# A change to a kernel

A Trainium2 kernel in Tile for eight cores. Each change is traced through the code before it is run; then its result is given, and at the end why.

## The inputs

From the reference program:

~~~python
D_MODEL = 1024
BATCH = 1
SEQ = 1024
DEPTH = 1
N_META = 16
CHUNK = 128
PAD = CHUNK - N_META
HEAD_DIM = 64
SB_HEADS = 4
SB_W = SB_HEADS * HEAD_DIM
SSD_HEADS = 8
SSD_W = SSD_HEADS * HEAD_DIM
SSD_GROUPS = 2
SSD_STATE = 128
SSD_CONV = 4
SSD_CONV_DIM = SSD_W + 2 * SSD_GROUPS * SSD_STATE
HG_HEADS = 4
HG_DK = 64
HG_DV = 64
HG_W = HG_HEADS * HG_DV
D_MIX = SB_W + SSD_W + HG_W
D_FF = 4 * D_MODEL
EPS = 1e-6
TINY = 1e-30
IN_SIZES = (SB_W, SB_W, SB_W,
            SSD_W, SSD_W, SSD_GROUPS * SSD_STATE, SSD_GROUPS * SSD_STATE, SSD_HEADS,
            HG_HEADS * HG_DK, HG_HEADS * HG_DK, HG_W, HG_W)
D_IN = 3 * SB_W + 2 * SSD_W + 2 * SSD_GROUPS * SSD_STATE + SSD_HEADS + 2 * HG_HEADS * HG_DK + 2 * HG_W
kernel_name = 'hymba_sb_ssd_hgrn2_block'
_first_inputs = setup_float32
_narrow_inputs = setup_float32
~~~

The reference program's inputs, by name, type and shape, before any split over the cores:

~~~text
x: bfloat16 [1, 1024, 1024]
meta_tokens: bfloat16 [16, 1024]
hg_lb_logits: bfloat16 [1, 256]
norm_mix_w: bfloat16 [1, 1024]
w_in: bfloat16 [1, 1024, 3336]
sb_q_norm: bfloat16 [1, 64]
sb_k_norm: bfloat16 [1, 64]
sb_out_norm: bfloat16 [1, 4, 64]
ssd_conv_w: bfloat16 [1, 4, 1024]
ssd_conv_b: bfloat16 [1, 1024]
ssd_dt_bias: bfloat16 [1, 8]
ssd_A_log: bfloat16 [1, 8]
ssd_D: bfloat16 [1, 8]
ssd_norm_w: bfloat16 [1, 2, 256]
hg_out_norm: bfloat16 [1, 4, 64]
w_out: bfloat16 [1, 1024, 1024]
norm_mlp_w: bfloat16 [1, 1024]
w_up: bfloat16 [1, 1024, 4096]
w_down: bfloat16 [1, 4096, 1024]
~~~

## The kernel

This version passes the check below. Parts that the changes do not touch are left out, as marked.

~~~python
import ml_dtypes
import numpy as np
import concourse.bass as bass
from concourse import mybir
from concourse.replica_groups import get_cc_xor_peer_info
F32 = mybir.dt.float32
BF = mybir.dt.bfloat16
ACT = mybir.ActivationFunctionType
ALU = mybir.AluOpType
AX = mybir.AxisListType
GROUPS = [list(range(8))]
EPS = 1e-6
NEG = -1e30
NT = 147
OWN = 19
LOG_TINY = 69.07755278982137
NUP = 4
HG_LEVELS = [64, 32, 16, 8, 4, 2, 1]
LOG_EXP = "natural_log_exp_and_others"
EXP_TANH = "exp_and_others"
def input_shard_spec():
    return {}
def _head_table():
    i = np.arange(128)
    blk = (i[:, None] // 64 == i[None, :] // 64) / 64.0
    return np.concatenate([np.eye(128), blk, np.full((128, 128), 1.0 / 1024)], axis=1)
def _bf16_table():
    i = np.arange(128)
    later = (i[:, None] > i[None, :]).astype(np.float64)
    strict = np.where(i[:, None] < i[None, :], 0.0, NEG)
    neg = np.where(i[:, None] <= i[None, :], 0.0, NEG)
    hg = np.zeros((128, 6, 32))
    s = (i % 32)[:, None]
    t = np.arange(32)[None, :]
    for n, b in enumerate([16, 8, 4, 2, 1]):
        hg[:, n] = (s // (2 * b) == t // (2 * b)) & (s % (2 * b) < b) & (t % (2 * b) >= b)
    hg[:, 5] = s == t
    return dict(later=later, upto=1.0 - later, strict=strict, neg=neg, hg=hg.reshape(128, 192))
def _core_table():
    t = np.zeros((8, 32), np.float32)
    for c in range(8):
        for s in range(8):
            t[c, 2 + s] = 0.0 if s < c else NEG
            t[c, 10 + s] = 1.0 if s < c else 0.0
    return t
def _sel_table():
    t = np.zeros((8, 19, 19))
    for c in range(8):
        t[c] = np.eye(19)
        if c == 0:
            for j in range(3):
                t[0, 16 + j, 16 + j] = 0.0
                t[0, 13 + j, 16 + j] = 1.0
    return t.reshape(8 * 19, 19)
def kernel(tc, ins, outs):
    with tc.manual_schedule():
        _body(tc, ins, outs)
def _body(tc, ins, outs):
    nc = tc.nc
    out = outs[0]
    V, A, G, T, SY = nc.vector, nc.scalar, nc.gpsimd, nc.tensor, nc.sync
    with tc.sbuf_pool(name="sb", bufs=1) as sb, tc.psum_pool(name="ps", bufs=1) as pp:
        def maker(pool):
            def f(shape, dt, name):
                return pool.tile(shape, dt, name=name, tag=name)
            return f
        S = maker(sb)
        pe = tc.sbuf_pool(name="early", bufs=1)
        SE = maker(pe.__enter__())
        def P(shape, dt=F32):
            return pp.tile(shape, dt, name="bank", tag="bank", bufs=5)
        def X(shape, dt=F32):
            return pp.tile(shape, dt, name="aux", tag="aux", bufs=3)
        def dram(a, name):
            return nc.inline_tensor(a, name=name)
# ... lines 76 to 91 left out
        hgbuf = S([128, 3072], F32, "hgbuf")
        wqkv = hgbuf[:].bitcast(BF).rearrange("p (k n) -> p k n", k=8)
        def load_qkv(c0, ks):
            for k in ks:
                SY.dma_start(out=wqkv[:, k : k + 4, c0 : c0 + 256], in_=w_in[0, k * 128 : (k + 4) * 128, c0 : c0 + 256].rearrange("(k p) n -> p k n", p=128))
        ht = S([128, 384], BF, "ht")
        A.dma_start(out=ht[:], in_=head_d[:, :])
# ... lines 99 to 101 left out
        G.dma_start(out=nw[0:8, :], in_=ins["norm_mix_w"][0].rearrange("(t p) -> t p", p=128))
        G.dma_start(out=nw[8:16, :], in_=ins["norm_mlp_w"][0].rearrange("(t p) -> t p", p=128))
        x2 = SE([19, 1024], BF, "x2")
        G.dma_start(out=x2[0:16, :], in_=ins["meta_tokens"][:, :])
        small = SE([34, 128], BF, "small")
        G.dma_start(out=small[32:33, :].rearrange("o (a b) -> o a b", a=2), in_=ins["sb_q_norm"][:, :].unsqueeze(1).to_broadcast([1, 2, 64]))
        G.dma_start(out=small[33:34, :].rearrange("o (a b) -> o a b", a=2), in_=ins["sb_k_norm"][:, :].unsqueeze(1).to_broadcast([1, 2, 64]))
        G.dma_start(out=small[0:32, :], in_=ins["ssd_conv_w"][0].rearrange("j (t p) -> (j t) p", p=128))
        cb8 = SE([128, 128], BF, "cb8")
        V.memset(cb8[:], 0.0)
        G.dma_start(out=cb8[0:8, :], in_=ins["ssd_conv_b"][0].rearrange("(t p) -> t p", p=128))
        b8 = S([128, 24], BF, "b8")
        G.dma_start(out=b8[:, 0:8], in_=ins["ssd_dt_bias"][0:1, :].to_broadcast([128, 8]))
        G.dma_start(out=b8[:, 8:16], in_=ins["ssd_A_log"][0:1, :].to_broadcast([128, 8]))
        G.dma_start(out=b8[:, 16:24], in_=ins["ssd_D"][0:1, :].to_broadcast([128, 8]))
# ... lines 117 to 126 left out
        def load_w(t, c0, n, ks):
            for k in ks:
                SY.dma_start(out=t[:, k, :], in_=w_in[0, k * 128 : (k + 1) * 128, c0 : c0 + n])
        tf = S([128, f32cat.shape[1]], F32, "tf")
        tab = S([128, cat.shape[1]], BF, "tab")
        abuf = S([128, 8256], BF, "abuf")
# ... lines 133 to 153 left out
        nhg = S([128, 256], BF, "nhg")
# ... lines 155 to 157 left out
        def load_up(tile, g):
            for k in range(0, 8, 2):
                SY.dma_start(out=tile[:, k : k + 2, :], in_=ins["w_up"][0, k * 128 : (k + 2) * 128, g * 512 : (g + 1) * 512].rearrange("(k p) n -> p k n", p=128))
        wup = {}
# ... lines 162 to 166 left out
        def rsqrt(dst, src, scale):
            A.activation(dst, src, ACT.Ln, bias=eps[0 : src.shape[0], :], scale=scale)
            A.activation(dst, dst, ACT.Exp, scale=-0.5)
# ... lines 170 to 172 left out
        def warm(n):
            pz_ = P([128, 512])
            for _ in range(n):
                T.matmul(pz_[:], lhsT=zt[:, 0:128], rhs=zt, start=True, stop=True)
# ... lines 177 to 193 left out
        V.tensor_copy(out=nwc[:], in_=pt[:])
# ... lines 195 to 204 left out
        V.tensor_tensor(out=ym[:], in0=pxm[:], in1=nwc[:, 0:8].unsqueeze(2).to_broadcast([128, 8, 19]), op=ALU.mult)
# ... lines 206 to 226 left out
        rr = SE([128, 2, NT], F32, "rr")
        def proj_pass(ps, c0, lo_col, src, ts=(0, 1)):
            for t in ts:
                for k in range(8):
                    w = wqkv[:, k, c0 + t * 128 : c0 + (t + 1) * 128]
                    T.matmul(ps[:, t, :], lhsT=w, rhs=src[:, k, lo_col:NT], start=(k == 0 and t == 0 and src is xh), stop=(k == 7 and src is xl), skip_group_check=True)
        def scale_rows(ps, lo_col, name):
            n = NT - lo_col
            nrm = SE([128, 2, n], F32, "n" + name)
            V.tensor_tensor(out=nrm[:], in0=ps[:], in1=rbc[:, lo_col:NT].unsqueeze(1).to_broadcast([128, 2, n]), op=ALU.mult)
            sq = SE([128, 2, n], BF, "sq" + name)
            A.activation(sq[:], nrm[:], ACT.Square)
            return nrm, sq
        def head_rsqrt(sq, n):
            pss = P([128, 2, n])
            T.matmul(pss[:], lhsT=blk, rhs=sq[:], start=True, stop=True)
            r = rr[:, :, 0:n]
            rsqrt(r, pss[:], 1.0)
            return r
# ... lines 246 to 255 left out
        def norm_k(k):
            V.scalar_tensor_tensor(out=xn[:, k, OWN:NT], in0=pxo[k // 4][:, k % 4, :], scalar=nwc[:, k : k + 1], in1=rbc[:, OWN:NT], op0=ALU.mult, op1=ALU.mult)
# ... lines 258 to 260 left out
        V.tensor_copy(out=cols[:], in_=pt[:])
# ... lines 262 to 268 left out
        V.tensor_tensor(out=xn[:, :, 0:OWN], in0=ym[:], in1=rbc[:, 0:OWN].unsqueeze(1).to_broadcast([128, 8, OWN]), op=ALU.mult)
        V.scalar_tensor_tensor(out=nk[:], in0=nk[:], scalar=cols[:, 33:34], in1=rk, op0=ALU.mult, op1=ALU.mult)
        V.tensor_copy(out=mk[:, :, 0, :], in_=nk[:, :, OWN:NT])
        V.tensor_tensor(out=mk[:, :, 1, :], in0=nk[:, :, OWN:NT], in1=mk[:, :, 0, :], op=ALU.subtract)
        def row_proj(ps, w, c0, n, own=True):
            lo_t, hi_t = (OWN, NT) if own else (0, 128)
            for k in range(8):
                T.matmul(ps, lhsT=xn[:, k, lo_t:hi_t], rhs=w[:, k, c0 : c0 + n], start=(k == 0), stop=(k == 7))
        def make_diag(eng, ts):
            for t in ts:
                for j in range(4):
                    eng.tensor_scalar(out=diag[:, t, j, :], in0=ident, scalar1=cols[:, j * 8 + t : j * 8 + t + 1], scalar2=0.5, op0=ALU.mult, op1=ALU.mult)
# ... lines 281 to 284 left out
        V.tensor_copy(out=mine[:, 512:768], in_=pv[:])
# ... lines 286 to 296 left out
        V.tensor_scalar(out=qwc[:], in0=cols[:, 32:33], scalar1=0.125, scalar2=None, op0=ALU.mult)
        V.tensor_copy(out=km[:, :, 0, :], in_=nk[:, :, 0:16])
        V.tensor_tensor(out=km[:, :, 1, :], in0=nk[:, :, 0:16], in1=km[:, :, 0, :], op=ALU.subtract)
        V.tensor_scalar(out=cb8[:], in0=cb8[:], scalar1=0.5, scalar2=None, op0=ALU.mult)
# ... lines 301 to 304 left out
        V.scalar_tensor_tensor(out=nq[:], in0=nq[:], scalar=qwc[:], in1=rq, op0=ALU.mult, op1=ALU.mult)
        V.tensor_copy(out=qh[:], in_=nq[:])
        V.tensor_tensor(out=ql[:], in0=nq[:], in1=qh[:], op=ALU.subtract)
# ... lines 308 to 328 left out
        V.tensor_tensor(out=dtr[:, 0:8], in0=pdt[:, 0:8], in1=b8[:, 0:8], op=ALU.add)
        V.tensor_tensor(out=dtr[0:16, 8:16], in0=pdm[0:16, :], in1=b8[0:16, 0:8], op=ALU.add)
        dt2 = S([128, 16], F32, "dt2")
        V.tensor_scalar(out=dt2[:], in0=dtr[:], scalar1=40.0, scalar2=None, op0=ALU.min)
        nl = S([128, 2, NT], F32, "nl")
        V.tensor_scalar(out=nl[:], in0=pf[:], scalar1=-1.0, scalar2=40.0, op0=ALU.mult, op1=ALU.min)
        A.activation(dt2[:], dt2[:], ACT.Exp)
        A.activation(dt2[:], dt2[:], ACT.Ln, bias=1.0)
        A.activation(nl[:], nl[:], ACT.Exp)
        A.activation(nl[:], nl[:], ACT.Ln, bias=1.0)
        A.preload_act_table_set("softplus")
        graw = SE([128, 256], F32, "graw")
        V.tensor_copy(out=graw[:], in_=pg)
        vi = S([128, 256], BF, "vi")
        V.tensor_copy(out=vi[:], in_=pi)
        qraw = SE([128, 2, 128], F32, "qraw")
        V.tensor_copy(out=qraw[:], in_=pq[:])
        sp = S([128, 8, 512], BF, "sp")
        def z_pair(slots, out_aps, biases, n, diag_mask=False):
# ... lines 348 to 352 left out
            for si, kap in enumerate(slots):
                for hp in range(2):
                    for khl, qt in ((0, qh), (1, qh), (0, ql)):
                        for par, z in ((0, za), (1, zb)):
                            r0, r1 = par * 64, par * 64 + 64
                            first = khl == 0 and qt is qh and not diag_mask
                            T.matmul(z[:, si, hp, :], lhsT=kap[r0:r1, hp, khl, :], rhs=qt[r0:r1, hp, :], start=first, stop=(qt is ql), skip_group_check=diag_mask)
            for si in range(len(slots)):
                for par, z in ((0, za), (1, zb)):
                    kw = {} if biases[si] is None else dict(bias=biases[si])
                    A.activation(out_aps[si][:, par * 256 : par * 256 + 256].rearrange("p (a b) -> p a b", a=2), z[:, si], ACT.Softplus, **kw)
        ek = every[:, :, 0:512].rearrange("p r (a b c) -> p r a b c", a=2, b=2)
        def z_slots(s0, s1):
            z_pair([ek[:, s] for s in range(s0, s1)], [sp[:, s, :] for s in range(s0, s1)], [cc[:, 2 + s : 3 + s] for s in range(s0, s1)], 128)
        z_pair([mk], [sp[:, 7, :]], [None], 128, True)
        z_pair([km], [spm[0:16, :]], [None], 16)
        vim = S([16, 256], BF, "vim")
        A.activation(vim[:], pim[0:16, :], ACT.Copy)
        V.tensor_tensor(out=dt2[:], in0=dt2[:], in1=dtr[:], op=ALU.max)
        dt, dtm = dt2[:, 0:8], dt2[0:16, 8:16]
        pa = S([128, 8], F32, "pa")
        V.tensor_tensor(out=pa[:], in0=dt, in1=aneg[:], op=ALU.mult)
        pam = S([16, 8], F32, "pam")
        V.tensor_tensor(out=pam[:], in0=dtm, in1=aneg[0:16, :], op=ALU.mult)
        nah = S([128, 8], BF, "nah")
        V.tensor_scalar(out=nah[:], in0=pa[:], scalar1=-1.0, scalar2=None, op0=ALU.mult)
        nal = S([128, 8], BF, "nal")
        V.scalar_tensor_tensor(out=nal[:], in0=pa[:], scalar=-1.0, in1=nah[:], op0=ALU.mult, op1=ALU.subtract)
        V.scalar_tensor_tensor(out=nl[:], in0=pf[:], scalar=-1.0, in1=nl[:], op0=ALU.mult, op1=ALU.max)
        spf = S([128, 2, NT], F32, "spf")
        V.tensor_tensor(out=spf[:], in0=pf[:], in1=nl[:], op=ALU.add)
        kg = S([128, 2, NT], BF, "kg")
        G.tensor_scalar(out=nsb[:], in0=nsb[:], scalar1=-1.0, scalar2=None, op0=ALU.mult)
        G.tensor_scalar(out=nssd[:], in0=nssd[:], scalar1=0.5, scalar2=None, op0=ALU.mult)
        make_diag(G, (3,))
        qg = S([128, 2, 2, 128], BF, "qg")
        G.memset(qg[:], 0.0)
        dec = [S([128, 4, 128], F32, "dec%d" % g) for g in range(2)]
        def decay_matrix(g):
            sgm = X([128, 4, 128])
            T.matmul(sgm[:], lhsT=ident, rhs=neg.unsqueeze(1).to_broadcast([128, 4, 128]), start=True, stop=False, skip_group_check=True)
            for j in range(4):
                h = g * 4 + j
                for n_ in (nah, nal):
                    T.matmul(sgm[:, j, :], lhsT=n_[:, h : h + 1].to_broadcast([128, 128]), rhs=upto, start=False, stop=(n_ is nal and j == 3), skip_group_check=True)
            return sgm
        def decay_exp(g, sgm):
            for j in range(4):
                A.activation(dec[g][:, j, :], sgm[:, j, :], ACT.Exp, bias=acs[:, g * 4 + j : g * 4 + j + 1])
        pc = X([128, 32])
        sg0 = decay_matrix(0)
        z_slots(0, 2)
        sg1 = decay_matrix(1)
        tot_out = mine2f[:, 256:266]
        T.matmul(pc[:, 0:8], lhsT=triu, rhs=pa[:], start=True, stop=True)
        T.matmul(pc[:, 8:16], lhsT=onesf, rhs=pa[:], start=True, stop=True)
        T.matmul(pc[0:16, 16:24], lhsT=triu[0:16, 0:16], rhs=pam[:], start=True, stop=True)
        T.matmul(pc[0:16, 24:32], lhsT=onesf[0:16, 0:16], rhs=pam[:], start=True, stop=True)
        cn = S([128, 2, 128], F32, "cn")
        V.tensor_scalar(out=nl[:], in0=nl[:], scalar1=LOG_TINY, scalar2=None, op0=ALU.min)
        for t in range(2):
            V.tensor_tensor_scan(out=cn[:, t, :], data0=onesf, data1=nl[:, t, OWN:NT], initial=0.0, op0=ALU.mult, op1=ALU.add)
        cm = S([128, 2, 16], F32, "cm")
        for t in range(2):
            V.tensor_tensor_scan(out=cm[:, t, :], data0=onesf[:, 0:16], data1=nl[:, t, 0:16], initial=0.0, op0=ALU.mult, op1=ALU.add)
        acs = S([128, 16], F32, "acs")
        V.tensor_copy(out=acs[:], in_=pc[:, 0:16])
        acm = S([16, 16], F32, "acm")
        V.tensor_copy(out=acm[:], in_=pc[0:16, 16:32])
        wend = S([128, 8], F32, "wend")
        V.tensor_tensor(out=wend[:], in0=acs[:, 0:8], in1=acs[:, 8:16], op=ALU.subtract)
        wendm = S([16, 8], F32, "wendm")
        V.tensor_tensor(out=wendm[:], in0=acm[:, 0:8], in1=acm[:, 8:16], op=ALU.subtract)
        de = SE([128, 2, 144], F32, "de")
        V.tensor_tensor(out=de[:, :, 0:128], in0=cn[:, :, 127:128].to_broadcast([128, 2, 128]), in1=cn[:], op=ALU.subtract)
        V.tensor_tensor(out=de[:, :, 128:144], in0=cm[:, :, 15:16].to_broadcast([128, 2, 16]), in1=cm[:], op=ALU.subtract)
        G.tensor_copy(out=tot_out[:, 0:8], in_=acs[:, 8:16])
        G.tensor_copy(out=tot_out[:, 8:10], in_=cn[:, :, 127])
        dl = hgbuf[:, 0:2048].rearrange("p (a b) -> p a b", a=8)
        el = hgbuf[:, 2048:3072].bitcast(BF).rearrange("p (a b) -> p a b", a=8)
        cnf = cn[:].rearrange("p a b -> p (a b)")
        for n, b in enumerate(HG_LEVELS):
            cv = cnf.rearrange("p (m c) -> p m c", c=2 * b)
            dv = dl[:, n, :].rearrange("p (m c) -> p m c", c=2 * b)
# ... lines 437 to 440 left out
        V.tensor_copy(out=dl[:, 7, :], in_=cnf)
# ... lines 442 to 445 left out
        ee = SE([128, 2, 144], BF, "ee")
        A.activation(ee[:], de[:], ACT.Exp, scale=-1.0)
        A.activation(kg[:], spf[:], ACT.Exp, scale=-1.0)
        A.activation(wend[:], wend[:], ACT.Exp)
        A.activation(wendm[:], wendm[:], ACT.Exp)
        tq = SE([128, 2, 128], BF, "tq")[:]
        A.activation(tq, qraw[:], ACT.Tanh, scale=0.5)
        A.activation(el, dl, ACT.Exp, scale=-1.0)
        sg = S([128, 256], F32, "sg")
        A.activation(sg[:], graw[:], ACT.Tanh, scale=0.5)
        ea = S([128, 8], F32, "ea")
        A.activation(ea[:], acs[:, 0:8], ACT.Exp, scale=-1.0)
        ggs, ws = {}, {}
        order = [7, 6, 5, 4, 3, 2, 1, 0, 8]
        abf = abuf[:].bitcast(F32)
        def gexp(n):
            s = order[n]
            np_ = 16 if s == 8 else 128
            ggs[n] = abf[0:np_, (n % 4) * 512 : (n % 4 + 1) * 512]
            A.activation(ggs[n], spm[0:16, :] if s == 8 else sp[:, s, :], ACT.Exp, scale=-1.0)
        sz = S([128, 512], F32, "sz")
        groups = ((0, 3), (3, 6), (6, 8))
        pu = [P([128, t1 - t0, NT]) for t0, t1 in groups]
        for k in range(8):
            for (t0, t1), ps in zip(groups, pu):
                for t in range(t0, t1):
                    T.matmul(ps[:, t - t0, :], lhsT=wx[:, k, t * 128 : (t + 1) * 128], rhs=xn[:, k, :], start=(k == 0 and t == t0), stop=(k == 7), skip_group_check=True)
        decay_exp(0, sg0)
        decay_exp(1, sg1)
        for (t0, t1), ps in zip(groups[0:2], pu):
            V.tensor_copy(out=u[:, t0:t1, 3:150], in_=ps[:])
        A.activation(u[:, 6:8, 3:150], pu[2][:], ACT.Copy)
        ke = SE([128, 2, 144], BF, "ke")
        V.tensor_tensor(out=ke[:, :, 0:128], in0=ee[:, :, 0:128], in1=kg[:, :, OWN:NT], op=ALU.mult)
        V.tensor_tensor(out=ke[:, :, 128:144], in0=ee[:, :, 128:144], in1=kg[:, :, 0:16], op=ALU.mult)
        xbc = S([128, 8, NT], BF, "xbc")
        def conv_mm(t0, t1):
            ps = P([128, t1 - t0, NT])
            for t in range(t0, t1):
                T.matmul(ps[:, t - t0, :], lhsT=cb8[:], rhs=ident[:, t : t + 1].to_broadcast([128, NT]), start=True, stop=False)
                for j in range(4):
                    T.matmul(ps[:, t - t0, :], lhsT=diag[:, t, j, :], rhs=u[:, t, j : j + NT], start=False, stop=(j == 3))
            return ps
        def conv_act(ps, t0, t1):
            A.activation(th[:, t0:t1, :], ps[:], ACT.Tanh)
            V.scalar_tensor_tensor(out=xbc[:, t0:t1, :], in0=th[:, t0:t1, :], scalar=1.0, in1=ps[:], op0=ALU.add, op1=ALU.mult)
        pc0 = conv_mm(0, 3)
        conv_act(pc0, 0, 3)
        pc1 = conv_mm(3, 6)
        conv_act(pc1, 3, 6)
        pc2 = conv_mm(6, 8)
        ptr = P([128, 6, 128], BF)
        pke = P([128, 4, 128], BF)
        for t in range(2):
            T.transpose(pke[:, t, :], ke[:, t, 0:128], ident)
        for t in range(2):
            T.transpose(pke[0:16, 2 + t, :], ke[:, t, 128:144], ident)
        pz = P([128, 512])
        def z_step(k):
            T.matmul(pz[:], lhsT=xn[:, k, OWN:NT], rhs=wz[:, k, :], start=(k == 0), stop=(k == 7))
        z_step(0)
        z_step(1)
        for t in range(3):
            T.transpose(ptr[:, t, :], xbc[:, t, OWN:NT], ident)
        conv_act(pc2, 6, 8)
        ker = SE([128, 256], BF, "ker")
        A.activation(ker[:], pke[:, 0:2, :].rearrange("p a b -> p (a b)"), ACT.Copy)
        kerm = SE([16, 256], BF, "kerm")
        A.activation(kerm[:], pke[0:16, 2:4, :].rearrange("p a b -> p (a b)"), ACT.Copy)
        z_step(2)
        z_step(3)
        for t in range(3, 6):
            T.transpose(ptr[:, t, :], xbc[:, t, OWN:NT], ident)
        phs = P([128, 4, 64])
        for h in range(4):
            r0 = (h % 2) * 64
            T.matmul(phs[r0 : r0 + 64, h // 2, :], lhsT=ker[:, h * 64 : (h + 1) * 64], rhs=vi[:, h * 64 : (h + 1) * 64], start=True, stop=True)
        for h in range(4):
            r0 = (h % 2) * 64
            T.matmul(phs[r0 : r0 + 64, 2 + h // 2, :], lhsT=kerm[:, h * 64 : (h + 1) * 64], rhs=vim[:, h * 64 : (h + 1) * 64], start=True, stop=True)
        rows = S([128, 768], BF, "rows")
        V.tensor_copy(out=rows[:], in_=ptr[:].rearrange("p a b -> p (a b)"))
        A.activation(mine2[:, 544:672].rearrange("p (a b) -> p a b", a=2), phs[:, 0:2, :], ACT.Copy)
        hsm = S([128, 2, 64], F32, "hsm")
        A.activation(hsm[:], phs[:, 2:4, :], ACT.Copy)
        def hb(ap, n):
            return ap.unsqueeze(2).to_broadcast([n, 8, 64])
        def h3(ap):
            return ap.rearrange("p (h d) -> p h d", h=8)
# ... lines 535 to 537 left out
        V.tensor_tensor(out=wdt[:], in0=wend[:], in1=dt, op=ALU.mult)
        xwd = SE([128, 512], BF, "xwd")
        V.tensor_tensor(out=h3(xwd[:]), in0=h3(rows[:, 0:512]), in1=hb(wdt[:], 128), op=ALU.mult)
        pst = P([128, 512])
        for g in range(2):
            T.matmul(pst[:, g * 256 : (g + 1) * 256], lhsT=rows[:, 512 + g * 128 : 640 + g * 128], rhs=xwd[:, g * 256 : (g + 1) * 256], start=True, stop=True)
        gexp(0)
        A.activation(mine2[:, 0:512], pst[:], ACT.Copy)
        ptm = P([128, 6, 128], BF)
        for t in range(6):
            T.transpose(ptm[:, t, :], xbc[:, t, 0:128], ident)
        xdt = S([128, 512], BF, "xdt")
        G.tensor_tensor(out=h3(xdt[:]), in0=h3(rows[:, 0:512]), in1=hb(dt, 128), op=ALU.mult)
        A.activation(rowsm[0:16, :], ptm[0:16].rearrange("p a b -> p (a b)"), ACT.Copy)
        qs = S([128, 2, 128], BF, "qs")
        V.scalar_tensor_tensor(out=qs[:], in0=tq, scalar=1.0, in1=qraw[:], op0=ALU.add, op1=ALU.mult)
        V.tensor_tensor(out=wendm[:], in0=wendm[:], in1=dtm, op=ALU.mult)
        kq = abuf[:, 6144:7936].rearrange("p (a b) -> p a b", a=7)
        ko = abuf[:, 7936:8192]
        V.tensor_copy(out=ko.rearrange("p (a b) -> p a b", a=2), in_=kg[:, :, OWN:NT])
        qo = qs[:].rearrange("p a b -> p (a b)")
        def kq_level(n):
            b = HG_LEVELS[n]
            ev = el[:, n, :].rearrange("p (m c) -> p m c", c=2 * b)
            ov = kq[:, n, :].rearrange("p (m c) -> p m c", c=2 * b)
            kv = ko.rearrange("p (m c) -> p m c", c=2 * b)
            qv = qo.rearrange("p (m c) -> p m c", c=2 * b)
            V.tensor_tensor(out=ov[:, :, 0:b], in0=ev[:, :, 0:b], in1=kv[:, :, 0:b], op=ALU.mult)
            V.tensor_tensor(out=ov[:, :, b : 2 * b], in0=ev[:, :, b : 2 * b], in1=qv[:, :, b : 2 * b], op=ALU.mult)
        for n in range(7):
            kq_level(n)
        A.activation(sz[:], pz[:], ACT.Tanh, scale=0.5)
        V.scalar_tensor_tensor(out=sz[:], in0=sz[:], scalar=1.0, in1=pz[:], op0=ALU.add, op1=ALU.mult)
        V.tensor_copy(out=wup[1][0:1, 0, 0:1], in_=mine2[0:1, 0:1])
        for g in range(1, NUP):
            load_up(wup[g], g)
        every2f = S([128, 8, 336], F32, "every2")
        every2 = every2f[:].bitcast(BF)
        with tc.collective(replica_groups=GROUPS, shared_outs=[every2f[:]], sems=1) as co:
            (recv,) = co.sems
            co.remote_dma_broadcast_einops(every2f[:], mine2f[:], remote_sem=recv, repeat="R p f -> S p R f")
            sc0 = hgbuf[:, 1024:1280].bitcast(BF)
            G.memset(sc0, 0.0)
            G.tensor_tensor(out=h3(xwm[0:16, :]), in0=h3(rowsm[0:16, 0:512]), in1=hb(wendm[:], 16), op=ALU.mult)
            xD = S([128, 512], BF, "xD")
            G.tensor_tensor(out=h3(xD[:]), in0=h3(rows[:, 0:512]), in1=hb(b8[:, 16:24], 128), op=ALU.mult)
            co.wait_inc(recv, 16, acquire=[every2f[:]])
        osb = X([128, 4, 64])
        ev_ = every[:, :, 512:768]
        suf = [X([128, 256]) for _ in range(2)]
        eb = abuf[:, 4096:6144].rearrange("p (a b c) -> p a b c", a=2, b=4)
        def suffix(n):
            s = order[n]
            np_ = 16 if s == 8 else 128
            for par in range(2):
                c0 = par * 256
                src = spm[:, c0 : c0 + 256] if s == 8 else sp[:, s, c0 : c0 + 256]
                if n > 0:
                    T.matmul(suf[par][:], lhsT=upto, rhs=sp[:, order[n - 1], c0 : c0 + 256], start=False, stop=False, skip_group_check=True)
                T.matmul(suf[par][:], lhsT=later, rhs=src, start=(n == 0), stop=True, skip_group_check=True)
                j = (2 * n + par) % 4
                E_, w_ = eb[0:np_, 0, j, :], eb[0:np_, 1, j, :]
                A.activation(E_, suf[par][0:np_, :], ACT.Exp, scale=-1.0)
                ws[n, par] = w_
                V.scalar_tensor_tensor(out=w_, in0=ggs[n][:, c0 : c0 + 256], scalar=-1.0, in1=E_, op0=ALU.add, op1=ALU.mult)
        def attend(n):
            s = order[n]
            vsrc = vm[:] if s == 8 else (mine[:, 512:768] if s == 7 else ev_[:, s, :])
            for par in range(2):
                for hp in range(2):
                    h = hp * 2 + par
                    T.matmul(osb[:, h, :], lhsT=ws[n, par][:, hp * 128 : (hp + 1) * 128], rhs=vsrc[:, h * 64 : (h + 1) * 64], start=(n == 0 and h == 0), stop=(n == 8 and h == 3), skip_group_check=True)
        sc = hgbuf[:, 1024:1280].bitcast(BF).rearrange("p (a b) -> p a b", a=4)
        sd = hgbuf[:, 1920:2048].rearrange("p (a b) -> p a b", a=4)
        def hg_levels(par):
            r0, r1 = par * 64, par * 64 + 64
            pd = P([128, 2, 6, 32])
            for hp in range(2):
                for n in range(6):
                    for m in range(4):
                        c0 = hp * 128 + m * 32
                        lt = kq[r0:r1, n + 2, c0 : c0 + 32] if n < 5 else ko[r0:r1, c0 : c0 + 32]
                        rt = kq[r0:r1, n + 2, c0 : c0 + 32] if n < 5 else qo[r0:r1, c0 : c0 + 32]
                        T.matmul(pd[m * 32 : m * 32 + 32, hp, n, :], lhsT=lt, rhs=rt, start=True, stop=True, skip_group_check=True, tile_position=(r0, m * 32))
            po = P([128, 2, 128])
            for hp in range(2):
                c0 = hp * 128
                T.matmul(po[0:64, hp, 64:128], lhsT=kq[r0:r1, 0, c0 : c0 + 64], rhs=kq[r0:r1, 0, c0 + 64 : c0 + 128], start=True, stop=True, skip_group_check=True, tile_position=(r0, 0))
                for m in range(2):
                    c1 = c0 + m * 64
                    T.matmul(po[m * 64 : m * 64 + 32, hp, m * 64 + 32 : m * 64 + 64], lhsT=kq[r0:r1, 1, c1 : c1 + 32], rhs=kq[r0:r1, 1, c1 + 32 : c1 + 64], start=True, stop=True, skip_group_check=True, tile_position=(r0, m * 64))
            md = hgbuf[:, 1536:1920].rearrange("p (h n t) -> p h n t", h=2, n=6)
            for hp in range(2):
                V.tensor_tensor(out=md[:, hp], in0=pd[:, hp], in1=hgm, op=ALU.mult)
            V.tensor_copy(out=sc[0:64, par::2, 64:128], in_=po[0:64, :, 64:128])
            for m in range(2):
                V.tensor_copy(out=sc[m * 64 : m * 64 + 32, par::2, m * 64 + 32 : m * 64 + 64], in_=po[m * 64 : m * 64 + 32, :, m * 64 + 32 : m * 64 + 64])
            V.tensor_reduce(out=sd[:, par::2, :], in_=md.rearrange("p h n t -> p h t n"), op=ALU.add, axis=AX.X)
        gexp(1)
        suffix(0)
        gexp(2)
        gexp(3)
        hg_levels(0)
        suffix(1)
        gexp(4)
        attend(0)
        A.preload_act_table_set(LOG_EXP)
        hg_levels(1)
        V.scalar_tensor_tensor(out=sg[:], in0=sg[:], scalar=1.0, in1=graw[:], op0=ALU.add, op1=ALU.mult)
        psm = P([128, 512])
        stm = S([128, 512], BF, "stm")
        def meta_state():
            for g in range(2):
                T.matmul(psm[:, g * 256 : (g + 1) * 256], lhsT=rowsm[:, 512 + g * 128 : 640 + g * 128], rhs=xwm[:, g * 256 : (g + 1) * 256], start=True, stop=True)
            A.activation(stm[:], psm[:], ACT.Copy)
        meta_state()
        pe.__exit__(None, None, None)
        pw = tc.sbuf_pool(name="wup", bufs=1, reuse_waits="tile")
        SW = maker(pw.__enter__())
        for g in range(NUP, 8):
            wup[g] = SW([128, 8, 512], BF, "wup%d" % g)
        pm = tc.sbuf_pool(name="mix", bufs=1, reuse_waits="tile")
        es_m = pm.__enter__()
        SM = maker(es_m)
        for g in range(NUP, 8):
            load_up(wup[g], g)
        suffix(2)
        gexp(5)
        attend(1)
        tm = SM([128, 10, 8], F32, "tm")
        V.tensor_tensor(out=tm[:], in0=every2f[:, :, 256:266].rearrange("p i h -> p h i"), in1=cc[:, 10:18].unsqueeze(1).to_broadcast([128, 10, 8]), op=ALU.mult)
        pre = SM([128, 10, 8], F32, "pre")
        V.tensor_tensor_scan(out=pre[:].rearrange("p a b -> p (a b)"), data0=reset10, data1=tm[:].rearrange("p a b -> p (a b)"), initial=0.0, op0=ALU.mult, op1=ALU.add)
        lw = SM([128, 10, 8], F32, "lw")
        V.tensor_tensor(out=lw[:], in0=pre[:], in1=pre[:, :, 7:8].to_broadcast([128, 10, 8]), op=ALU.subtract)
        V.tensor_tensor(out=lw[:], in0=lw[:], in1=cc[:, 2:10].unsqueeze(1).to_broadcast([128, 10, 8]), op=ALU.add)
        sw = SM([128, 8, 512], BF, "sw")
        W_ = SM([128, 10, 8], F32, "W_")
        wm = SM([128, 10], F32, "wm")
        shw = SM([128, 8, 2, 64], BF, "shw")
        def weigh(eng, s):
            src, wt = (stm[:], wm[:, 0:8].unsqueeze(2)) if s == 7 else (every2[:, s, 0:512], W_[:, 0:8, s : s + 1])
            eng.tensor_tensor(out=h3(sw[:, s, :]), in0=h3(src), in1=wt.to_broadcast([128, 8, 64]), op=ALU.mult)
        ydz = hgbuf[:, 0:512]
        sze = hgbuf[:, 512:1024]
        yt = hgbuf[:, 1024:1536]
        suffix(3)
        A.activation(W_[:], lw[:], ACT.Exp)
        A.activation(wm[:], pre[:, :, 7], ACT.Exp, scale=-1.0)
        G.tensor_tensor(out=h3(sze), in0=h3(sz[:]), in1=hb(ea[:], 128), op=ALU.mult)
        for s in range(1, 7):
            weigh(G, s)
        G.tensor_tensor(out=shw[:, 7], in0=hsm[:], in1=wm[:, 8:10].unsqueeze(2).to_broadcast([128, 2, 64]), op=ALU.mult)
        G.tensor_tensor(out=shw[:, 0:7], in0=every2[:, 0:7, 544:672].rearrange("p s (a b) -> p s a b", a=2), in1=W_[:, 8:10, 0:7].rearrange("p h s -> p s h").unsqueeze(3).to_broadcast([128, 7, 2, 64]), op=ALU.mult)
        weigh(V, 0)
        weigh(V, 7)
        gexp(6)
        attend(2)
        pcb = P([128, 2, 128])
        for g in range(2):
            T.matmul(pcb[:, g, :], lhsT=xbc[:, 4 + g, OWN:NT], rhs=xbc[:, 6 + g, OWN:NT], start=True, stop=True)
        Mt = SM([128, 8, 128], BF, "Mt")
        for g in range(2):
            V.tensor_tensor(out=Mt[:, g * 4 : g * 4 + 4, :], in0=pcb[:, g : g + 1, :].to_broadcast([128, 4, 128]), in1=dec[g][:], op=ALU.mult)
        for m in range(4):
            V.tensor_copy(out=sc[m * 32 : m * 32 + 32, :, m * 32 : m * 32 + 32], in_=sd[m * 32 : m * 32 + 32])
        suffix(4)
        gexp(7)
        attend(3)
        pyd = P([128, 512])
        T.matmul(pyd[:], lhsT=ident, rhs=xD[:], start=True, stop=False, skip_group_check=True)
        for h in range(8):
            T.matmul(pyd[:, h * 64 : (h + 1) * 64], lhsT=Mt[:, h, :], rhs=xdt[:, h * 64 : (h + 1) * 64], start=False, stop=(h == 7), skip_group_check=True)
        V.tensor_tensor(out=ydz, in0=pyd[:], in1=sz[:], op=ALU.mult)
        ohg = P([128, 4, 64])
        for h in range(4):
            T.matmul(ohg[:, h, :], lhsT=sc[:, h, :], rhs=vi[:, h * 64 : (h + 1) * 64], start=(h == 0), stop=False, skip_group_check=True)
        for par in range(2):
            r0, r1 = par * 64, par * 64 + 64
            V.tensor_tensor(out=qg[r0:r1, :, par, :], in0=el[r0:r1, 7, :].rearrange("p (a b) -> p a b", a=2), in1=qs[r0:r1], op=ALU.mult)
        V.scalar_tensor_tensor(out=sg[:], in0=sg[:], scalar=0.25, in1=nhg[:], op0=ALU.mult, op1=ALU.mult)
        suffix(5)
        gexp(8)
        attend(4)
        suffix(6)
        attend(5)
        sss = SM([128, 2], F32, "sss")
        def cross(g):
            c = slice(g * 256, (g + 1) * 256)
            pyo = P([128, 256])
            for s in range(8):
                T.matmul(pyo[:], lhsT=xbc[:, 6 + g, OWN:NT], rhs=sw[:, s, c], start=(s == 0), stop=(s == 7))
            V.tensor_tensor(out=yt[:, c], in0=pyo[:], in1=sze[:, c], op=ALU.mult)
            V.tensor_tensor(out=yt[:, c], in0=yt[:, c], in1=ydz[:, c], op=ALU.add)
            ysq = SM([128, 256], BF, "ysq%d" % g)
            A.activation(ysq[:], yt[:, c], ACT.Square, accum_out=sss[:, g : g + 1])
        suffix(7)
        cross(0)
        attend(6)
        cross(1)
        suffix(8)
        rsqrt(sss[:], sss[:], 0.25 / 256)
        attend(7)
        for h in range(4):
            for s in range(8):
                T.matmul(ohg[:, h, :], lhsT=qg[:, h // 2, h % 2, :], rhs=shw[:, s, h // 2, :], start=False, stop=(h == 3 and s == 7), skip_group_check=True)
        attend(8)
        orow = S([128, 1024], BF, "orow")
        hsq = SM([128, 8, 64], F32, "hsq")
        A.activation(hsq[:, 0:4, :], ohg[:], ACT.Square, scale=0.5)
        A.activation(hsq[:, 4:8, :], osb[:], ACT.Square)
        for g in range(2):
            V.scalar_tensor_tensor(out=orow[:, 256 + g * 256 : 512 + g * 256], in0=yt[:, g * 256 : (g + 1) * 256], scalar=sss[:, g : g + 1], in1=nssd[:, g * 256 : (g + 1) * 256], op0=ALU.mult, op1=ALU.mult)
        oT = hgbuf[:, 1536:2048].bitcast(BF).rearrange("p (a b) -> p a b", a=8)
        def o_transpose(k0, k1):
            pt = P([128, k1 - k0, 128], BF)
            for k in range(k0, k1):
                T.transpose(pt[:, k - k0, :], orow[:, k * 128 : (k + 1) * 128], ident)
            A.activation(oT[:, k0:k1, :], pt[:], ACT.Copy)
        hss = SM([128, 8], F32, "hss")
        o_transpose(2, 6)
        V.tensor_reduce(out=hss[:], in_=hsq[:], op=ALU.add, axis=AX.X)
        rsqrt(hss[:], hss[:], 1.0 / 64)
        for h in range(4):
            V.scalar_tensor_tensor(out=orow[:, 768 + h * 64 : 832 + h * 64], in0=ohg[:, h, :], scalar=hss[:, h : h + 1], in1=sg[:, h * 64 : (h + 1) * 64], op0=ALU.mult, op1=ALU.mult)
        for h in range(4):
            V.scalar_tensor_tensor(out=orow[:, h * 64 : (h + 1) * 64], in0=osb[:, h, :], scalar=hss[:, 4 + h : 5 + h], in1=nsb[:, h * 64 : (h + 1) * 64], op0=ALU.mult, op1=ALU.mult)
        pm.__exit__(None, None, None)
        pl = tc.sbuf_pool(name="late", bufs=1, reuse_waits="tile")
        es_l = pl.__enter__()
        SL = maker(es_l)
# ... lines 769 to 773 left out
        uT = sp[:].rearrange("p a (b c) -> p (a b) c", c=128)
        rls = [hgbuf[:, 2048 + j * 512 : 2560 + j * 512] for j in range(2)]
        wdn = [abuf[:, j * 4096 : (j + 1) * 4096].rearrange("p (k n) -> p k n", k=8) for j in range(2)]
        wdn += [SL([128, 8, 512], BF, "wdn%d" % j) for j in range(2)]
        def load_down(tile, f0, c0):
            for f in range(0, 8, 2):
                SY.dma_start(out=tile[:, f : f + 2, :], in_=ins["w_down"][0, (f0 + f) * 128 : (f0 + f + 2) * 128, c0 : c0 + 512].rearrange("(k p) n -> p k n", p=128))
        for j in range(4):
            load_down(wdn[j], j * 8, 0)
        ph = [X([128, 4, 128]) for _ in range(2)]
        for d in range(8):
            T.matmul(ph[d // 4][:, d % 4, :], lhsT=xo[:, d * 128 : (d + 1) * 128], rhs=ident, start=(d % 4 == 0), stop=False, skip_group_check=True)
        def w_out(k0, k1, last):
            for d in range(8):
                for k in range(k0, k1):
                    T.matmul(ph[d // 4][:, d % 4, :], lhsT=wo[:, k, d * 128 : (d + 1) * 128], rhs=oT[:, k, :], start=False, stop=(last and k == k1 - 1), skip_group_check=True)
                if last and d % 4 == 3:
                    for e in range(d - 3, d + 1):
                        if e % 2:
                            A.activation(hT[:, e, :], ph[e // 4][:, e % 4, :], ACT.Copy, scale=nwc[:, 8 + e : 9 + e])
                        else:
                            V.tensor_scalar(out=hT[:, e, :], in0=ph[e // 4][:, e % 4, :], scalar1=nwc[:, 8 + e : 9 + e], scalar2=None, op0=ALU.mult)
        w_out(2, 6, False)
        o_transpose(6, 8)
        o_transpose(0, 2)
        w_out(6, 8, False)
        w_out(0, 2, True)
        def h_split():
            for c in range(2):
                A.activation(hhi[:, c * 4 : c * 4 + 4, :], ph[c][:], ACT.Copy)
                V.tensor_tensor(out=hlo[:, c * 4 : c * 4 + 4, :], in0=ph[c][:], in1=hhi[:, c * 4 : c * 4 + 4, :], op=ALU.subtract)
        def h_rows():
            for c in range(2):
                ps = P([128, 512])
                for d in range(4):
                    for src in (hhi, hlo):
                        T.matmul(ps[:, d * 128 : (d + 1) * 128], lhsT=src[:, c * 4 + d, :], rhs=ident, start=(src is hhi and d == 0), stop=(src is hlo), skip_group_check=True)
                V.tensor_copy(out=h_[:, c * 512 : (c + 1) * 512], in_=ps[:])
            A.activation(hlo[:].rearrange("p a b -> p (a b)"), h_[:], ACT.Square, accum_out=ss[:])
            A.activation(ss[:], ss[:], ACT.Ln, bias=eps[:], scale=1.0 / 1024)
            A.activation(ss[:], ss[:], ACT.Exp, scale=-1.0)
        def down(ps, f, c0, n):
            w = wdn[f // 8] if c0 == 0 else wup[f // 8]
            o0 = c0 % 512
            T.matmul(ps, lhsT=uT[:, f, :], rhs=w[:, f % 8, o0 : o0 + n], start=(f == 0), stop=(f == 31))
        for g in range(8):
            ps = P([128, 4, 128])
            for f in range(4):
                for k in range(8):
                    T.matmul(ps[:, f, :], lhsT=wup[g][:, k, f * 128 : (f + 1) * 128], rhs=hT[:, k, :], start=(k == 0), stop=(k == 7))
            rl = rls[g % 2]
            A.activation(rl, ps[:].rearrange("p a b -> p (a b)"), ACT.Relu)
            V.tensor_tensor(out=uT[:, g * 4 : g * 4 + 4, :].rearrange("p a b -> p (a b)"), in0=rl, in1=rl, op=ALU.mult)
            if g < 4:
# ... lines 828 to 833 left out
        def landing(c0, n):
            return every[:, :, c0 : c0 + n] if c0 < 768 else every2[:, :, c0 - 768 : c0 - 768 + n]
        with tc.collective(replica_groups=GROUPS, shared_outs=[every[:], every2f[:]], sems=len(pieces)) as co:
            for (c0, n), sem in zip(pieces, co.sems):
                land = landing(c0, n)
                ps = P([128, n])
                for f in range(32):
                    down(ps[:], f, c0, n)
                V.scalar_tensor_tensor(out=land[:, 0, :], in0=ps[:], scalar=ss[:], in1=h_[:, c0 : c0 + n], op0=ALU.mult, op1=ALU.add)
                for arm in tc.SwitchCoreId([mybir.EngineType.Pool], n=128):
                    r = arm.logical % 8
# ... lines 845 to 857 left out
~~~

## The check

Each version is built for the chip and then run in the instruction-level simulator with its race detector on. The run must end, and the outputs must be finite and agree with the reference within bounds. A version can fail by a data race, a semaphore race, a deadlock, NaN or inf, wrong values, a read of memory that it has not written, or a refusal by the build. The simulator fills memory that was never written with NaN and refuses most reads of bytes that still belong to an earlier tile. Tile gives a tile its slot at its first write; tiles of one tag take their slots in the order in which the code first writes them, while other ready work may be reordered; a deadlock over slots is found when the kernel is built.

## Change 1, to the kernel above

~~~diff
--- before.py
+++ after.py
@@ -384,6 +384,7 @@
         kg = S([128, 2, NT], BF, "kg")
         G.tensor_scalar(out=nsb[:], in0=nsb[:], scalar1=-1.0, scalar2=None, op0=ALU.mult)
         G.tensor_scalar(out=nssd[:], in0=nssd[:], scalar1=0.5, scalar2=None, op0=ALU.mult)
+        G.tensor_scalar(out=nhg[:], in0=nhg[:], scalar1=0.25, scalar2=None, op0=ALU.mult)
         make_diag(G, (3,))
         qg = S([128, 2, 2, 128], BF, "qg")
         G.memset(qg[:], 0.0)
@@ -396,9 +397,8 @@
                 for n_ in (nah, nal):
                     T.matmul(sgm[:, j, :], lhsT=n_[:, h : h + 1].to_broadcast([128, 128]), rhs=upto, start=False, stop=(n_ is nal and j == 3), skip_group_check=True)
             return sgm
-        def decay_exp(g, sgm):
-            for j in range(4):
-                A.activation(dec[g][:, j, :], sgm[:, j, :], ACT.Exp, bias=acs[:, g * 4 + j : g * 4 + j + 1])
+        def decay_exp(g, sgm, j):
+            A.activation(dec[g][:, j, :], sgm[:, j, :], ACT.Exp, bias=acs[:, g * 4 + j : g * 4 + j + 1])
         pc = X([128, 32])
         sg0 = decay_matrix(0)
         z_slots(0, 2)
@@ -470,11 +470,14 @@
             for (t0, t1), ps in zip(groups, pu):
                 for t in range(t0, t1):
                     T.matmul(ps[:, t - t0, :], lhsT=wx[:, k, t * 128 : (t + 1) * 128], rhs=xn[:, k, :], start=(k == 0 and t == t0), stop=(k == 7), skip_group_check=True)
-        decay_exp(0, sg0)
-        decay_exp(1, sg1)
-        for (t0, t1), ps in zip(groups[0:2], pu):
+        for j in range(4):
+            decay_exp(0, sg0, j)
+        for (t0, t1), ps in zip(groups, pu):
             V.tensor_copy(out=u[:, t0:t1, 3:150], in_=ps[:])
-        A.activation(u[:, 6:8, 3:150], pu[2][:], ACT.Copy)
+        G.memset(hgbuf[:, 1024:1280], 0.0)
+        G.tensor_scalar(out=sg[:], in0=sg[:], scalar1=1.0, scalar2=None, op0=ALU.add)
+        G.tensor_tensor(out=sg[:], in0=sg[:], in1=graw[:], op=ALU.mult)
+        G.tensor_tensor(out=sg[:], in0=sg[:], in1=nhg[:], op=ALU.mult)
         ke = SE([128, 2, 144], BF, "ke")
         V.tensor_tensor(out=ke[:, :, 0:128], in0=ee[:, :, 0:128], in1=kg[:, :, OWN:NT], op=ALU.mult)
         V.tensor_tensor(out=ke[:, :, 128:144], in0=ee[:, :, 128:144], in1=kg[:, :, 0:16], op=ALU.mult)
@@ -489,10 +492,28 @@
         def conv_act(ps, t0, t1):
             A.activation(th[:, t0:t1, :], ps[:], ACT.Tanh)
             V.scalar_tensor_tensor(out=xbc[:, t0:t1, :], in0=th[:, t0:t1, :], scalar=1.0, in1=ps[:], op0=ALU.add, op1=ALU.mult)
+        qs = S([128, 2, 128], BF, "qs")
+        V.scalar_tensor_tensor(out=qs[:], in0=tq, scalar=1.0, in1=qraw[:], op0=ALU.add, op1=ALU.mult)
+        kq = abuf[:, 6144:7936].rearrange("p (a b) -> p a b", a=7)
+        ko = abuf[:, 7936:8192]
+        V.tensor_copy(out=ko.rearrange("p (a b) -> p a b", a=2), in_=kg[:, :, OWN:NT])
+        qo = qs[:].rearrange("p a b -> p (a b)")
+        def kq_level(n):
+            b = HG_LEVELS[n]
+            ev = el[:, n, :].rearrange("p (m c) -> p m c", c=2 * b)
+            ov = kq[:, n, :].rearrange("p (m c) -> p m c", c=2 * b)
+            kv = ko.rearrange("p (m c) -> p m c", c=2 * b)
+            qv = qo.rearrange("p (m c) -> p m c", c=2 * b)
+            V.tensor_tensor(out=ov[:, :, 0:b], in0=ev[:, :, 0:b], in1=kv[:, :, 0:b], op=ALU.mult)
+            V.tensor_tensor(out=ov[:, :, b : 2 * b], in0=ev[:, :, b : 2 * b], in1=qv[:, :, b : 2 * b], op=ALU.mult)
+        kq_level(6)
         pc0 = conv_mm(0, 3)
         conv_act(pc0, 0, 3)
+        kq_level(5)
+        decay_exp(1, sg1, 0)
         pc1 = conv_mm(3, 6)
         conv_act(pc1, 3, 6)
+        decay_exp(1, sg1, 1)
         pc2 = conv_mm(6, 8)
         ptr = P([128, 6, 128], BF)
         pke = P([128, 4, 128], BF)
@@ -508,6 +529,10 @@
         for t in range(3):
             T.transpose(ptr[:, t, :], xbc[:, t, OWN:NT], ident)
         conv_act(pc2, 6, 8)
+        kq_level(4)
+        kq_level(3)
+        decay_exp(1, sg1, 2)
+        decay_exp(1, sg1, 3)
         ker = SE([128, 256], BF, "ker")
         A.activation(ker[:], pke[:, 0:2, :].rearrange("p a b -> p (a b)"), ACT.Copy)
         kerm = SE([16, 256], BF, "kerm")
@@ -549,22 +574,8 @@
         xdt = S([128, 512], BF, "xdt")
         G.tensor_tensor(out=h3(xdt[:]), in0=h3(rows[:, 0:512]), in1=hb(dt, 128), op=ALU.mult)
         A.activation(rowsm[0:16, :], ptm[0:16].rearrange("p a b -> p (a b)"), ACT.Copy)
-        qs = S([128, 2, 128], BF, "qs")
-        V.scalar_tensor_tensor(out=qs[:], in0=tq, scalar=1.0, in1=qraw[:], op0=ALU.add, op1=ALU.mult)
         V.tensor_tensor(out=wendm[:], in0=wendm[:], in1=dtm, op=ALU.mult)
-        kq = abuf[:, 6144:7936].rearrange("p (a b) -> p a b", a=7)
-        ko = abuf[:, 7936:8192]
-        V.tensor_copy(out=ko.rearrange("p (a b) -> p a b", a=2), in_=kg[:, :, OWN:NT])
-        qo = qs[:].rearrange("p a b -> p (a b)")
-        def kq_level(n):
-            b = HG_LEVELS[n]
-            ev = el[:, n, :].rearrange("p (m c) -> p m c", c=2 * b)
-            ov = kq[:, n, :].rearrange("p (m c) -> p m c", c=2 * b)
-            kv = ko.rearrange("p (m c) -> p m c", c=2 * b)
-            qv = qo.rearrange("p (m c) -> p m c", c=2 * b)
-            V.tensor_tensor(out=ov[:, :, 0:b], in0=ev[:, :, 0:b], in1=kv[:, :, 0:b], op=ALU.mult)
-            V.tensor_tensor(out=ov[:, :, b : 2 * b], in0=ev[:, :, b : 2 * b], in1=qv[:, :, b : 2 * b], op=ALU.mult)
-        for n in range(7):
+        for n in range(3):
             kq_level(n)
         A.activation(sz[:], pz[:], ACT.Tanh, scale=0.5)
         V.scalar_tensor_tensor(out=sz[:], in0=sz[:], scalar=1.0, in1=pz[:], op0=ALU.add, op1=ALU.mult)
@@ -576,8 +587,6 @@
         with tc.collective(replica_groups=GROUPS, shared_outs=[every2f[:]], sems=1) as co:
             (recv,) = co.sems
             co.remote_dma_broadcast_einops(every2f[:], mine2f[:], remote_sem=recv, repeat="R p f -> S p R f")
-            sc0 = hgbuf[:, 1024:1280].bitcast(BF)
-            G.memset(sc0, 0.0)
             G.tensor_tensor(out=h3(xwm[0:16, :]), in0=h3(rowsm[0:16, 0:512]), in1=hb(wendm[:], 16), op=ALU.mult)
             xD = S([128, 512], BF, "xD")
             G.tensor_tensor(out=h3(xD[:]), in0=h3(rows[:, 0:512]), in1=hb(b8[:, 16:24], 128), op=ALU.mult)
@@ -629,9 +638,9 @@
             md = hgbuf[:, 1536:1920].rearrange("p (h n t) -> p h n t", h=2, n=6)
             for hp in range(2):
                 V.tensor_tensor(out=md[:, hp], in0=pd[:, hp], in1=hgm, op=ALU.mult)
-            V.tensor_copy(out=sc[0:64, par::2, 64:128], in_=po[0:64, :, 64:128])
+            A.activation(sc[0:64, par::2, 64:128], po[0:64, :, 64:128], ACT.Copy)
             for m in range(2):
-                V.tensor_copy(out=sc[m * 64 : m * 64 + 32, par::2, m * 64 + 32 : m * 64 + 64], in_=po[m * 64 : m * 64 + 32, :, m * 64 + 32 : m * 64 + 64])
+                A.activation(sc[m * 64 : m * 64 + 32, par::2, m * 64 + 32 : m * 64 + 64], po[m * 64 : m * 64 + 32, :, m * 64 + 32 : m * 64 + 64], ACT.Copy)
             V.tensor_reduce(out=sd[:, par::2, :], in_=md.rearrange("p h n t -> p h t n"), op=ALU.add, axis=AX.X)
         gexp(1)
         suffix(0)
@@ -643,7 +652,6 @@
         attend(0)
         A.preload_act_table_set(LOG_EXP)
         hg_levels(1)
-        V.scalar_tensor_tensor(out=sg[:], in0=sg[:], scalar=1.0, in1=graw[:], op0=ALU.add, op1=ALU.mult)
         psm = P([128, 512])
         stm = S([128, 512], BF, "stm")
         def meta_state():
@@ -661,9 +669,6 @@
         SM = maker(es_m)
         for g in range(NUP, 8):
             load_up(wup[g], g)
-        suffix(2)
-        gexp(5)
-        attend(1)
         tm = SM([128, 10, 8], F32, "tm")
         V.tensor_tensor(out=tm[:], in0=every2f[:, :, 256:266].rearrange("p i h -> p h i"), in1=cc[:, 10:18].unsqueeze(1).to_broadcast([128, 10, 8]), op=ALU.mult)
         pre = SM([128, 10, 8], F32, "pre")
@@ -671,6 +676,9 @@
         lw = SM([128, 10, 8], F32, "lw")
         V.tensor_tensor(out=lw[:], in0=pre[:], in1=pre[:, :, 7:8].to_broadcast([128, 10, 8]), op=ALU.subtract)
         V.tensor_tensor(out=lw[:], in0=lw[:], in1=cc[:, 2:10].unsqueeze(1).to_broadcast([128, 10, 8]), op=ALU.add)
+        suffix(2)
+        gexp(5)
+        attend(1)
         sw = SM([128, 8, 512], BF, "sw")
         W_ = SM([128, 10, 8], F32, "W_")
         wm = SM([128, 10], F32, "wm")
@@ -684,6 +692,11 @@
         suffix(3)
         A.activation(W_[:], lw[:], ACT.Exp)
         A.activation(wm[:], pre[:, :, 7], ACT.Exp, scale=-1.0)
+        for par in range(2):
+            r0, r1 = par * 64, par * 64 + 64
+            G.tensor_tensor(out=qg[r0:r1, :, par, :], in0=el[r0:r1, 7, :].rearrange("p (a b) -> p a b", a=2), in1=qs[r0:r1], op=ALU.mult)
+        for m in range(4):
+            G.tensor_copy(out=sc[m * 32 : m * 32 + 32, :, m * 32 : m * 32 + 32], in_=sd[m * 32 : m * 32 + 32])
         G.tensor_tensor(out=h3(sze), in0=h3(sz[:]), in1=hb(ea[:], 128), op=ALU.mult)
         for s in range(1, 7):
             weigh(G, s)
@@ -699,8 +712,6 @@
         Mt = SM([128, 8, 128], BF, "Mt")
         for g in range(2):
             V.tensor_tensor(out=Mt[:, g * 4 : g * 4 + 4, :], in0=pcb[:, g : g + 1, :].to_broadcast([128, 4, 128]), in1=dec[g][:], op=ALU.mult)
-        for m in range(4):
-            V.tensor_copy(out=sc[m * 32 : m * 32 + 32, :, m * 32 : m * 32 + 32], in_=sd[m * 32 : m * 32 + 32])
         suffix(4)
         gexp(7)
         attend(3)
@@ -712,15 +723,9 @@
         ohg = P([128, 4, 64])
         for h in range(4):
             T.matmul(ohg[:, h, :], lhsT=sc[:, h, :], rhs=vi[:, h * 64 : (h + 1) * 64], start=(h == 0), stop=False, skip_group_check=True)
-        for par in range(2):
-            r0, r1 = par * 64, par * 64 + 64
-            V.tensor_tensor(out=qg[r0:r1, :, par, :], in0=el[r0:r1, 7, :].rearrange("p (a b) -> p a b", a=2), in1=qs[r0:r1], op=ALU.mult)
-        V.scalar_tensor_tensor(out=sg[:], in0=sg[:], scalar=0.25, in1=nhg[:], op0=ALU.mult, op1=ALU.mult)
         suffix(5)
         gexp(8)
         attend(4)
-        suffix(6)
-        attend(5)
         sss = SM([128, 2], F32, "sss")
         def cross(g):
             c = slice(g * 256, (g + 1) * 256)
@@ -731,10 +736,12 @@
             V.tensor_tensor(out=yt[:, c], in0=yt[:, c], in1=ydz[:, c], op=ALU.add)
             ysq = SM([128, 256], BF, "ysq%d" % g)
             A.activation(ysq[:], yt[:, c], ACT.Square, accum_out=sss[:, g : g + 1])
+        suffix(6)
+        cross(0)
+        attend(5)
+        cross(1)
         suffix(7)
-        cross(0)
         attend(6)
-        cross(1)
         suffix(8)
         rsqrt(sss[:], sss[:], 0.25 / 256)
         attend(7)
@@ -789,7 +796,7 @@
                     T.matmul(ph[d // 4][:, d % 4, :], lhsT=wo[:, k, d * 128 : (d + 1) * 128], rhs=oT[:, k, :], start=False, stop=(last and k == k1 - 1), skip_group_check=True)
                 if last and d % 4 == 3:
                     for e in range(d - 3, d + 1):
-                        if e % 2:
+                        if d == 7:
                             A.activation(hT[:, e, :], ph[e // 4][:, e % 4, :], ACT.Copy, scale=nwc[:, 8 + e : 9 + e])
                         else:
                             V.tensor_scalar(out=hT[:, e, :], in0=ph[e // 4][:, e % 4, :], scalar1=nwc[:, 8 + e : 9 + e], scalar2=None, op0=ALU.mult)
~~~

### Trace

1. Hunks in order.
   - `nhg` is scaled by 0.25 on GpSimd.
   - `decay_exp` takes a `j`.
   - Group 0 of the decay stays early. All three `pu` tiles go to `u` on VectorE. A GpSimd memset of `hgbuf[:, 1024:1280]` and three GpSimd operations on `sg` are added.
   - `qs`, `ko` and `kq` (in `abuf`) move ahead of the convolution. `kq_level` 6, 5, 4, 3 and the four `decay_exp(1, ...)` calls are interleaved with it, and `range(3)` remains late.
   - The late `sc0` memset goes.
   - The `po` to `sc` copies move to ScalarE.
   - The late `sg` operations go.
   - `tm`, `pre` and `lw` precede `suffix(2)`.
   - The `qg` products and the diagonal `sc` copies move to GpSimd.
   - `cross(0)` and `cross(1)` move up around `attend(5)`.
   - The `hT` engine is chosen by `d` instead of `e % 2`.

2. Does the early memset erase live data? `dl = hgbuf[:, 0:2048]` has eight rows of 256, so columns 1024:1280 are `dl[:, 4, :]`. Its reader is `A.activation(el, dl, ACT.Exp, scale=-1.0)`, which the code writes before the memset, so the dependency tracker sees a write after a read on `hgbuf` and orders it. `el` occupies 2048:3072 and is untouched. The first printed later writers of 1024:1280 are the `sc` copies in `hg_levels`, and `yt = hgbuf[:, 1024:1536]` is written only in `cross`. The fp32 zero has the same bytes as the former bf16 zeros. The zeros therefore survive until `sc` needs them, as far as the printed lines show. The definition of `th` is left out, so its place is not guessed at.

3. Is `sg` still the same value? Before: `(tanh + 1) * graw`, then `(sg * 0.25) * nhg`. After: `sg + 1`, times `graw`, times `nhg`, with `nhg` already multiplied by 0.25. Scaling bf16 by a power of two is exact in the normal range, and no other printed line reads `nhg`. The shapes are all `[128, 256]`. `graw` lives in the early pool, and the new reader stands before `pe.__exit__`. The operands are all in SBUF, which GpSimd can reach. The three chained GpSimd operations keep partition ranges fixed, so each core reads only its own partitions; Tile adds the waits as well. The fill of `nhg` is on left-out lines between its allocation and this use; the old code needed it too. The value is preserved.

4. Could holding `sg1` longer stall the `aux` tag? It has three slots, and `pc`, `sg0` and `sg1` occupy them. `pc` is read by `acs` and `acm`. The next printed `X` tiles are `osb` and the two `suf`, first written by `suffix(0)` and `attend(0)`, well after `decay_exp(1, sg1, 3)`. The four trips give j = 0, 1, 2, 3, filling `dec[1][:, 0..3, :]` before `Mt` reads it. The bias slice runs `acs[:, 4:5]` to `acs[:, 7:8]`, inside the copied columns 0:8. No slot request waits on a later release here.

5. Bank rotation through the convolution: `pu` takes three of five slots, `pc0` and `pc1` the others, `pc2`, `ptr` and `pke` reuse `pu[0..2]`, and `pz` and `phs` reuse `pc0` and `pc1`. The releases of `pu` are now three VectorE copies at the head of the section. VectorE then does `ke`, `qs`, `ko` and `kq_level(6)`, needing `tq`, `el`, `kg` and `ee`, all activations earlier on ScalarE. Next is `conv_act(pc0)`, whose Tanh follows only `decay_exp(0)` on ScalarE and the PE matmuls. PE waits for `u`, which came first on VectorE. `decay_exp(1, sg1, 0)` follows that Tanh and needs only `sg1` and `acs`. There is no cycle.

6. Does the early `kq` overwrite other `abuf` data? It writes 6144:7936, and `ko` 7936:8192. `abuf` has 8256 columns, equal to 8 x 1032, which suggests input weights once lived there, although that line is left out. Any reader of those weights that the code writes before the new writes is tracked. `abf` slots cover bf16 columns 0:4096 (four times 512 fp32), and `eb` covers 4096:6144. Neither meets `kq`. Levels 6, 5, 4, 3 and then 0, 1, 2 fill all seven rows before `hg_levels`. `qs` and `ko` are written before level 6 reads them.

7. ScalarE copies from `po`: the written blocks are partitions 0:64, then 0:32 and 64:96, with the same slices as before. ScalarE may read PSUM and write bf16 to SBUF. The two-bank `pd`/`po` split leaves VectorE on `pd` and ScalarE on `po`. The Trainium skill's ScalarE activation page says copy is a filler in every table set, so `preload_act_table_set(LOG_EXP)` between the calls does no harm. The release of `po` by ScalarE depends on its PE matmuls.

8. GpSimd `qg` and diagonal `sc`: `qg[r0:r1, :, par, :]`, `el[r0:r1, 7]` viewed `[64, 2, 128]` and `qs[r0:r1]` agree at starts 0 and 64. The zero memset of `qg` precedes on the same queue, same partitions. For m = 0, 1, 3 the copies take partitions 0, 32 and 96, 32 each, from `sd` columns 1920:2048, which both `hg_levels` calls have written. PSUM is not involved. The `ohg` matmuls reading `sc` and later `qg` come after in the code.

9. `yt` shares bytes with `sc`: is `cross(0)` now too early? The `ohg` matmuls on `sc` stand before `suffix(5)`, and `cross(0)` after `suffix(6)`, so the write after read is still visible to the tracker. `sw`, `sze` and `ydz` are all written earlier. Live banks `ohg` and two `pyo` fit in five.

10. Ring `eb`, j = (2n + par) % 4: `suffix(6)` takes j = 0, 1, last used by n = 4, and `attend(4)` precedes. `suffix(7)` takes 2, 3 of n = 5; `attend(5)` precedes. `suffix(8)` follows `attend(6)`. The first move, `suffix(2)`, still follows `attend(0)`. `ggs` uses n % 4, and `gexp(5)` follows `suffix(1)`. Every reuse follows its reader.

11. `tm`, `pre` and `lw` need `every2f`, acquired by `co.wait_inc(recv, 16, acquire=[every2f[:]])`, and the tables in `cc`. Neither depends on `suffix(2)`. The mix pool's tags are single tiles, and the early pool's readers are all written before its exit. `sss` is complete after both crosses, before `rsqrt`.

12. `hT`: d = 3 handles e = 0..3 on VectorE from `ph[0]`; d = 7 handles e = 4..7 on ScalarE from `ph[1]`. All eight rows are written, and the two engines now read different banks.

13. No printed line yields a fault. The riskiest new access is the early clearing of `hgbuf[:, 1024:1280]`. It is closed by the earlier `A.activation(el, dl, ...)` and by the first printed `sc` write in `hg_levels`. The remaining doubt is the left-out placement of `th`. The forecast is a pass.

Verdict before the run: it passes the check (chance of passing: 83 in 100).

### Result

The version passed the check.

## Why change 1 passed

A near version deadlocked:

~~~text
concourse.bass_interp.DeadlockException: Deadlock detected!
Core 0, ins I-1160, BassTilePoolBoundary (release boundary of pool early) from kernel.py::658 deadlocked waiting for instruction I-1291, InstTensorScalarPtr from kernel.py::725 to complete in instruction I-1160
Core 0, ins I-1160, BassTilePoolBoundary (release boundary of pool early) from kernel.py::658 deadlocked waiting for instruction I-2446, BassTileRelease from test.py::544 to start in instruction I-1160
[cut]
~~~

From that version to this one:

~~~diff
--- before.py
+++ after.py
@@ -385,4 +385,5 @@
         G.tensor_scalar(out=nsb[:], in0=nsb[:], scalar1=-1.0, scalar2=None, op0=ALU.mult)
         G.tensor_scalar(out=nssd[:], in0=nssd[:], scalar1=0.5, scalar2=None, op0=ALU.mult)
+        G.tensor_scalar(out=nhg[:], in0=nhg[:], scalar1=0.25, scalar2=None, op0=ALU.mult)
         make_diag(G, (3,))
         qg = S([128, 2, 2, 128], BF, "qg")
@@ -475,4 +476,7 @@
             V.tensor_copy(out=u[:, t0:t1, 3:150], in_=ps[:])
         G.memset(hgbuf[:, 1024:1280], 0.0)
+        G.tensor_scalar(out=sg[:], in0=sg[:], scalar1=1.0, scalar2=None, op0=ALU.add)
+        G.tensor_tensor(out=sg[:], in0=sg[:], in1=graw[:], op=ALU.mult)
+        G.tensor_tensor(out=sg[:], in0=sg[:], in1=nhg[:], op=ALU.mult)
         ke = SE([128, 2, 144], BF, "ke")
         V.tensor_tensor(out=ke[:, :, 0:128], in0=ee[:, :, 0:128], in1=kg[:, :, OWN:NT], op=ALU.mult)
@@ -723,6 +727,4 @@
         gexp(8)
         attend(4)
-        V.scalar_tensor_tensor(out=sg[:], in0=sg[:], scalar=1.0, in1=graw[:], op0=ALU.add, op1=ALU.mult)
-        V.scalar_tensor_tensor(out=sg[:], in0=sg[:], scalar=0.25, in1=nhg[:], op0=ALU.mult, op1=ALU.mult)
         sss = SM([128, 2], F32, "sss")
         def cross(g):
~~~

The place most easily broken is the lifetime of `graw`, made by `SE` in the pool "early". The change rewrites its last use, and that use must not stand behind work that needs the pool's released space; here it stays ahead of `pe.__exit__(None, None, None)`. The line that keeps this right is `G.tensor_tensor(out=sg[:], in0=sg[:], in1=graw[:], op=ALU.mult)`, placed just before `ke`.

The near version instead had `V.scalar_tensor_tensor(out=sg[:], in0=sg[:], scalar=1.0, in1=graw[:], op0=ALU.add, op1=ALU.mult)` after `attend(4)`, past the exit. Its message says the release boundary of pool early, I-1160, waits for I-1291, an InstTensorScalarPtr from `kernel.py::725`. Counting down the last hunk from its start, that number falls on this `graw` line. I-2446 is likely `graw`'s release; the message does not name the tile.

The way back is likely VectorE's own order. Before that line it must write mix tiles such as `tm`, whose pool opens after the exit, and those writes probably wait on the boundary. The message shows the boundary waiting on the late reader; the closing edge is cut off.

The rule, from message and code: under `manual_schedule`, a pool's last reader must not sit behind work that needs its released space. The deadlock is found when the kernel is built. The scaling of `nhg` only preserves the factor.

The trace in hindsight. The forecast was right. Step 3 decided it ("the new reader stands before `pe.__exit__`"), and step 11 says the same for the pool's other printed readers.

Step 5 is false in "`pc2`, `ptr` and `pke` reuse `pu[0..2]`, and `pz` and `phs` reuse `pc0` and `pc1`": first writes run `pc2`, `pke`, `pz`, `ptr`, `phs`, so `pz` precedes `ptr`. Its no-cycle finding stands.

Step 8 is false in "same partitions": the `qg` memset starts at 0 over 128, the products at 0 and 64 over 64 each, so the Q7 cores differ in the second. The queue alone does not order them; on a chip, not run. Step 8 also leaves out m = 2: the loop is `for m in range(4)`, so a fourth copy takes partitions 64:96, with the same outcome.

Step 6 guessed at `abuf`'s earlier contents, step 2 left `th` open; the simulator pass settles both for the checker.

To carry over. When a change moves the last read of a tile from a pool that is closed partway, check that the read stays before the pool's exit, or at least does not stand behind, or depend on, work that needs the pool's released space.
